# A change to a kernel

A Trainium2 kernel in raw Bass. Each change is traced through the code before it is run; then its result is given, and at the end why.

## The inputs

From the reference program:

~~~python
D_MODEL = 1024
BATCH = 1
SEQ = 1024
DEPTH = 2
DEC_BATCH = 8
DEC_SEQ = 8
PAST_LEN = 4096
PAGE_SIZE = 128
N_META = 16
W_A = D_MODEL // 4
W_B = D_MODEL // 4
W_C = D_MODEL // 2
D_MIX = W_A + W_B + W_C
H_A = 4
BW_A = W_A // H_A
CONV_W = 4
LRU_C = 8.0
HD_B = 64
H_B = W_B // HD_B
LORA_W = 32
LORA_A = 32
GN_EPS = 64e-5
H_C = 8
V_DIM = W_C // H_C
NOPE_DIM = 64
ROPE_DIM = 32
Q_RANK = D_MODEL // 4
KV_RANK = D_MODEL // 4
ROPE_THETA = 10000.0
Q_BLOCK = 128
ATTN_SCALE = (NOPE_DIM + ROPE_DIM) ** -0.5
DN_ALPHA = (2 * DEPTH) ** 0.25
DN_BETA = (8 * DEPTH) ** -0.25
_SEG = (W_A, W_A, W_B, W_B, Q_RANK, KV_RANK, ROPE_DIM, W_C)
D_IN = sum(_SEG)
SPLIT_IDX = tuple(int(i) for i in np.cumsum(_SEG)[:-1])
F32 = jnp.float32
NEG_INF = -1e30
kernel_name = 'hymba_rglru_rwkv7_mla_step'
~~~

The reference program's inputs, by name, type and shape:

~~~text
x_prompt: float32 [1, 1024, 1024]
x_sample: float32 [8, 8, 1024]
cache_ckv: float32 [2, 320, 128, 256]
cache_krope: float32 [2, 320, 128, 32]
state_conv: float32 [2, 8, 3, 256]
state_lru: float32 [2, 8, 256]
state_shift: float32 [2, 8, 256]
state_wkv: float32 [2, 8, 4, 64, 64]
page_table: int32 [8, 32]
meta_tokens: float32 [16, 1024]
w_in: float32 [2, 1024, 2080]
conv_w: float32 [2, 4, 256]
conv_b: float32 [2, 256]
lru_wr: float32 [2, 4, 64, 64]
lru_br: float32 [2, 256]
lru_wi: float32 [2, 4, 64, 64]
lru_bi: float32 [2, 256]
lru_lambda: float32 [2, 256]
rk_mix: float32 [2, 5, 256]
rk_wr: float32 [2, 256, 256]
rk_wk: float32 [2, 256, 256]
rk_wv: float32 [2, 256, 256]
rk_w0: float32 [2, 256]
rk_w1: float32 [2, 256, 32]
rk_w2: float32 [2, 32, 256]
rk_a0: float32 [2, 256]
rk_a1: float32 [2, 256, 32]
rk_a2: float32 [2, 32, 256]
rk_kk: float32 [2, 256]
rk_ka: float32 [2, 256]
rk_rk: float32 [2, 4, 64]
rk_gn_g: float32 [2, 256]
rk_gn_b: float32 [2, 256]
q_norm: float32 [2, 256]
kv_norm: float32 [2, 256]
w_uq: float32 [2, 256, 768]
w_uk: float32 [2, 256, 8, 64]
w_uv: float32 [2, 256, 8, 64]
w_out: float32 [2, 1024, 1024]
ln_g: float32 [2, 1024]
ln_b: float32 [2, 1024]
~~~

## The kernel

This version passes the check below. Parts that the changes do not touch are left out, as marked.

~~~python
from contextlib import ExitStack
import numpy as np
import concourse.bass as bass
from concourse import mybir
F32 = mybir.dt.float32
I32 = mybir.dt.int32
U32 = mybir.dt.uint32
ALU = mybir.AluOpType
ACT = mybir.ActivationFunctionType
AX = mybir.AxisListType.X
P = 128
DEPTH = 2
# ... lines 13 to 16 left out
NB, TS = 8, 8
# ... lines 18 to 20 left out
G = T // NG
GP = TP - 2 * G
WA = 256
CW = 4
LRU_C = 8.0
H_B, HD = 4, 64
# ... lines 27 to 29 left out
R = 256
# ... lines 31 to 42 left out
CH = 32
# ... lines 44 to 48 left out
for _n, _w in (("conv_w", 2 * CW), ("conv_b", 2), ("br", 2), ("bi", 2), ("lam", 2), ("mix", 10),
# ... lines 50 to 53 left out
C_ID, C_MX, C_ME, C_MS, C_MI, C_B32, C_ONE, C_GT, C_CAUS = range(9)
C_SQ = 9 * P
C_ROPE = C_SQ
C_ROW = C_ROPE + T
C_NEW = C_ROW + RT
C_EPS = C_NEW + 2 * TS
# ... lines 60 to 62 left out
def constants():
# ... lines 64 to 75 left out
    for n, m in enumerate(sq):
# ... lines 77 to 146 left out
        def sem(name, per_layer=True):
            if name not in named:
                named[name] = ctx.enter_context(nc.semaphore(name))
                if per_layer:
                    m.layer_sems.append(named[name].num)
            return named[name]
        m.sem = sem
        m.psum = ctx.enter_context(nc.psum_tensor("psum", [P, 8, 512], F32))
        m.bank = [m.psum[:, i, :] for i in range(8)]
# ... lines 156 to 187 left out
def project_block(nc, m):
    sem, layer, const = m.sem, m.layer, m.const
# ... lines 190 to 229 left out
    with nc.Block() as block:
# ... lines 231 to 341 left out
        def _(act):
# ... lines 343 to 345 left out
            nc.scalar.activation(lam[:, 1, :], lam[:, 0, :], ACT.Exp, scale=-1.0).then_inc(s_lam, 1)
            act.wait_ge(s_c8, 1)
            nc.scalar.activation(lam[:, 3, :], lam[:, 2, :], ACT.Ln).then_inc(s_lam, 1)
            for job, i in Z_JOBS:
                name = Z_TILES[i]
                if job == "z":
# ... lines 352 to 354 left out
                    for n in range(NG):
                        src = bank[n][:, 0:G]
                        w = G if n < 2 else GP
                        if name[0] == "g":
                            if (n, i) == (0, Z_TILES.index("g6")):
                                act.wait_ge(s_m2, 2)
                            last = nc.scalar.activation(mixed[:, b, span(n)], src, ACT.Silu)
                        elif name == "kr":
                            last = nc.scalar.copy(kr[64:P, span(n)], bank[n][64:P, 0:G])
                        elif name[:-1] in sq:
                            if (name, n) == ("ckv1", 0):
                                act.wait_ge(s_kr, 1)
                            nc.scalar.copy({"cq": cq, "ckv": ckv}[name[:-1]][:, b, span(n)], src)
                            last = nc.scalar.activation(sq[name[:-1]][:, b, span(n)], src, ACT.Square)
                        else:
# ... lines 370 to 373 left out
                            last = nc.scalar.copy(to[:, b, off + n * G:off + n * G + w], src[:, 0:w])
                            if n == 2:
                                last = nc.scalar.copy(smpl, src[:, GP:G].rearrange("p (s t) -> p s t", s=NB))
# ... lines 377 to 383 left out
                if job == "tanh":
                    act.wait_ge(s_c8, 6)
                    act.wait_ge(s_auxe, 12)
                    for b in range(2):
                        nc.scalar.activation(th[:, b, :], r_sb[:, b, :], ACT.Tanh,
                                             scale=c8[:, 1, b:b + 1]).then_inc(s_tanh, 1)
                if job == "exp":
                    act.wait_ge(s_tanh, 2)
                    for b in range(2):
                        nc.scalar.activation(r_sb[:, b, :], r_sb[:, b, :], ACT.Exp,
                                             scale=c8[:, 0, b:b + 1]).then_inc(s_exp, 1)
# ... lines 395 to 398 left out
                if job == "norm":
                    for n in range(NG):
# ... lines 401 to 404 left out
                        nc.scalar.activation(root[:, k % 2, :], aux[(AUX_AT[job, i] + n) % 2][:, 0:G], ACT.Sqrt,
                                             scale=1.0 / R, bias=const[:, C_EPS:C_EPS + 1]).then_inc(s_auxe, 1)
        @block.vector
        def _(dve):
# ... lines 409 to 429 left out
            for b in range(2):
                dve.wait_ge(s_ze, b + 1)
                for tap in range(CW):
                    w = par(m, "conv_w", 2 * tap + b)
                    for out, src in ((xc[:, b, 0:TP], ua[:, b, tap:tap + TP]),
                                     (smp(xc[:, b, :]), ua_s[b][:, :, tap:tap + TS])):
                        if tap == 0:
                            ins = nc.vector.tensor_scalar(out, src, w, par(m, "conv_b", b), ALU.mult, ALU.add)
                        else:
                            ins = nc.vector.scalar_tensor_tensor(out, src, w, out, ALU.mult, ALU.add)
# ... lines 440 to 466 left out
            for i, name in enumerate(("ckv", "cq")):
# ... lines 468 to 489 left out
BESIDE = {
    "prod": [("low", 1, 0), ("read", -1, 0), ("proj", 1, 0), ("norm", -2, 0)],
    "n2": [("proj", 1, 1), ("lora", 1, 0), ("write", -1, 0)],
    "z1": [("read", -1, 1), ("proj", 1, 2), ("decay", 1, 0), ("centre", -2, 0)],
    "z2": [("write", -1, 1), ("sums", 1, 0), ("finish", -2, 0)],
    "z3": [("read", -1, 2), ("keys_norm", 1, 0)],
    "mid": [("write", -1, 2), ("gate", -2, 0)],
    "zf": [("read", -1, 3), ("unit", 1, 0), ("keys_decay", 1, 0)],
    "wu": [("write", -1, 3), ("out", -1, 0), ("flip", 1, 0)],
    "wt": [("bonus", 1, 0), ("mix", 2, 0)]}
FRONT = [("mix", 0), ("low", 0), ("proj", 0), ("proj", 1), ("proj", 2), ("lora", 0), ("decay", 0), ("sums", 0),
         ("keys_norm", 0), ("unit", 0), ("keys_decay", 0), ("flip", 0), ("bonus", 0)]
RWKV_ORDER = [(f, 0, k) for f, k in FRONT] + [("mix", 1, 0)]
for _t in range(RT + 2):
    for _s in SOLVE:
        RWKV_ORDER += [(_n, _t + _d, _k) for _n, _d, _k in [(_s, 0, 0)] + BESIDE[_s] if 0 <= _t + _d < RT]
def rwkv_weights(m):
    w = Memory()
    w.rkw, w.w1, w.w2 = carve(m.work[:, X_AT + DK * T:], (2, 3, WA), (2, 2 * LORA), (2, WA))
    w.prow, w.s_in = carve(m.work[:, W_AT[1] + 8 * Z_COLS - 8 * Z_AT[Z_LOADS[-2]]:W_AT[0]], (7, WA), (NB, 2, HD))
    return w
def rwkv_block(nc, m):
    sem, layer, const = m.sem, m.layer, m.const
    s_ld = m.s_ld
    m.s_wq, m.s_wk, m.s_wuv = sem("s_wq"), sem("s_wk"), sem("s_wuv")
    s_fold = sem("s_fold")
    s_gnt = sem("s_gnt")
    s_mix = sem("s_mix")
    s_lo1 = sem("s_lo1")
    s_lo1e = sem("s_lo1e")
    s_rkv = sem("s_rkv")
    s_rkve = sem("s_rkve")
    s_lo2 = sem("s_lo2")
    s_lo2e = sem("s_lo2e")
    s_sg = sem("s_sg")
    s_kk = sem("s_kk")
    s_cum = sem("s_cum")
    s_p = sem("s_p2")
    s_sq = sem("s_sq2")
    s_ss = sem("s_ss")
    s_rn = sem("s_rn")
    s_keys = sem("s_keys")
    s_hat = sem("s_hat")
    s_fl = sem("s_fl")
    s_fle = sem("s_fle")
    s_bon = sem("s_bon")
    s_bv = sem("s_bv")
    s_pe = {k: sem("s_pe_" + k) for k in SOLVE}
    s_x = sem("s_x")
    s_pow = {k: sem("s_pow_" + k) for k in ("n2", "n4", "n8")}
    s_turn = {k: sem("s_turn_" + k) for k in ("n2", "n4", "z3")}
    s_akv = sem("s_akv")
    s_z = sem("s_z2")
    s_mid = sem("s_mid")
    s_wu = sem("s_wu")
    s_wte = sem("s_wte")
    s_rd = sem("s_rd")
    s_u = sem("s_u")
    s_wr = sem("s_wr")
    s_state = sem("s_state")
    s_o2 = sem("s_o2")
    s_ob = sem("s_ob")
    s_var = sem("s_var2")
    s_gr = sem("s_gr")
    s_nb = sem("s_nb")
    s_xh = sem("s_xh")
    s_on = sem("s_on")
    s_of = sem("s_of")
# ... lines 558 to 563 stand in the diff
     bbkm, rk, sc4, na, btkt, rt, bk, bv, pc, net, nd, z, n2, n2t, n4, n4t, n8, zt, mid, wu, wt, u, ob, stats,
     mv, nb, xh, on) = carve(
        m.work[:, 0:X_AT + DK * T], (2, 2, 2 * LORA), (1 + NB, 2, HD), (2, 2, HD),
        (2,), (10,), (2, P), (3, 2, P), (2, P), (WA,), (WA,), (3, WA), (2 * WA,), (WA,), (WA,), (4, WA), (WA,), (WA,),
        (2, H_B), (2, WA), (WA,), (H_B,), (2, 2, WA), (2, WA), (WA,), (3, 2, WA), (3, WA),
        (3, 2, P // CH), (H_B, CH), (H_B, CH), (5, H_B, CH), *([(H_B, CH)] * 7), (2, 2, 2 * P), (2, 2 * P),
        (2, P), (WA,), (H_B, 6), (H_B, 4), (H_B,), (WA,), (WA,))
    fm, X = carve(m.work[:, X_AT + DK * T + 2262:], (2, 2, 4 * P), (2, H_B, P))
    ident = const[:, 0:P]
    LOGD = 0.5 * float(np.exp(-0.5))
    C4 = P // CH
    def sqc(n):
        return const[:, n * P:(n + 1) * P]
    mask_x = sqc(C_MX)
    mask_e = const[:, C_ME * P:C_ME * P + CH]
    ident_c = const[:, C_ME * P + CH:C_ME * P + 2 * CH]
    def heads(x):
        return x.rearrange("p (h j) -> p h j", h=H_B)
    def per_head(x):
        return x.rearrange("p (h o) -> p h o", o=1).to_broadcast([P, H_B, HD])
    def flat(x):
        return x.rearrange("p a b -> p (a b)")
    def four(x):
        return x.rearrange("p (o n) -> p o n", o=1).to_broadcast([P, H_B, CH])
    def prm(n):
        return prow[:, n, :]
    def head(hf, p):
        return slice((2 * hf + p) * HD, (2 * hf + p + 1) * HD)
    def rows(c):
        return slice(CH * c, CH * (c + 1))
    NP_CH = -(-TP // CH)
    def chunk(t, c):
        return t * C4 + c if t < RT_P else NP_CH + (t - RT_P) * C4 + c
    def steps(t):
        if t >= RT_P:
            return [range(C4)]
        return [range(c, c + 1) for c in range(C4) if chunk(t, c) < NP_CH]
    def steps_to(t):
        return sum(len(steps(i)) for i in range(t))
    def state_in(q):
        return s_run[:, q % 2] if q < NP_CH else s_in[:, q - NP_CH]
    def state_out(q):
        return s_run[:, (q + 1) % 2] if q < NP_CH - 1 else s_out[:, q - NP_CH + 1]
    def run(stages):
        for stage, t, k in RWKV_ORDER:
            if stage in stages:
                stages[stage](t, k)
    N_LD = 16 * 6
    with nc.Block() as block:
        @block.sync
        def _(sp):
            pw = prompt_weights(m)
            for k in range(2):
                sp.dma_start(pw.wuq[:, k], m.wuq[layer, :, k].rearrange("p (h n) -> p h n", h=H_C)).then_inc(m.s_wq, 16)
            sp.dma_start(pw.wuk, m.wuk[layer]).then_inc(m.s_wk, 16)
            sp.dma_start(pw.wuv, m.wuv[layer]).then_inc(m.s_wuv, 16)
            sp.wait_ge(s_state, steps_to(RT) + 1)
            sp.dma_start(m.o_wkv[layer], s_out).then_inc(s_sto, 16)
            sp.wait_ge(s_sto, 16)
        @block.gpsimd
        def _(pool):
            half = const[:, C_EPS + 1:C_EPS + 2].to_broadcast([P, H_B])
            def keys_norm(t, _):
                pool.wait_ge(s_ss, t + 1)
                nc.gpsimd.tensor_tensor(ss[:, 1, :], ss[:, 0, :], half, ALU.pow).then_inc(s_rn, 1)
            def norm(t, _):
                pool.wait_ge(s_var, t + 1)
                nc.gpsimd.tensor_tensor(mv[:, :, 3], mv[:, :, 2], half, ALU.pow).then_inc(s_gr, 1)
            run({"keys_norm": keys_norm, "norm": norm})
        @block.tensor
        def _(pe):
            bank = m.bank
            def low(t, _):
                pe.wait_ge(s_fold, 1)
                if t >= 1:
                    pe.wait_ge(s_fle, 2 * t)
                for n in range(2):
                    for k in range(2):
                        last = nc.tensor.matmul(bank[7][0:2 * LORA, 0:P], wl[:, n, k, :],
                                                m.ub[:, k, 1 - n + t * P:1 - n + (t + 1) * P],
                                                start=n == 0 and k == 0, stop=n == 1 and k == 1)
                last.then_inc(s_lo1, 1)
            def proj(t, n):
                pe.wait_ge(s_mix, t + 1)
                if t >= 1:
                    pe.wait_ge(s_x, 3 * t - 2)
                if n == 2:
                    pe.wait_ge(s_rkve, 3 * t + 1)
                i = (1, 0, 2)[n]
                for k in range(2):
                    last = nc.tensor.matmul(bank[2 + n % 2][:, 0:WA], xm[:, i, k, :], rkw[:, k, i, :], start=k == 0, stop=k == 1)
                last.then_inc(s_rkv, 1)
            def lora(t, _):
                pe.wait_ge(s_lo1e, t + 1)
                for i in range(2):
                    last = nc.tensor.matmul(bank[7][:, i * WA:(i + 1) * WA], tw[0:LORA + 1, i, :], w2[0:LORA + 1, i, :],
                                            start=True, stop=True)
                last.then_inc(s_lo2, 1)
# ... lines 662 to 669 stand in the diff
                                            sqc(C_B32)[:, 0:P:CH], start=True, stop=True)
                last.then_inc(s_cum, 1)
            def flip(t, _):
                pe.wait_ge(s_keys, t + 1)
                if t >= 3:
                    pe.wait_ge(s_ofe, t - 2)
                for hf in range(2):
                    for i, x in enumerate((na[:, t % 2, 0], rt, btkt[:, 0], btkt[:, 1])):
                        last = nc.tensor.transpose(bank[(7, 2)[hf]][:, i * P:(i + 1) * P], x[:, hf * P:(hf + 1) * P],
                                                   ident)
                    last.then_inc(s_fl, 1)
            def prod(t, _):
                pe.wait_ge(s_fle, 2 * t + 2)
                for hf in range(2):
                    for i in range(2):
                        for c in range(C4):
                            for p in range(2):
                                f = fm[64 * p:64 * p + 64, t % 2, hf]
                                at = hf * P + i * 2 * CH
                                last = nc.tensor.matmul(
                                    bank[2 + p][rows(c), at:at + 2 * CH],
                                    f[:, (2 + i) * P + CH * c:(2 + i) * P + CH * (c + 1)],
                                    f[:, 0:2 * P].rearrange("p (e n) -> p e n", e=2)[:, :, rows(c)],
                                    start=True, stop=True)
                last.then_inc(s_pe["prod"], 1)
            def small(t, bank_, lhs, rhs):
                for g in range(H_B):
                    for c in range(C4):
                        last = nc.tensor.matmul(bank_[rows(c), g * CH:(g + 1) * CH], lhs[rows(c), g, 0:CH],
                                                rhs[rows(c), g, 0:CH], start=True, stop=True)
                return last
            def squares(t, _):
                pe.wait_ge(s_x, 3 * t + 2)
                if t >= 1:
                    pe.wait_ge(s_wu, t)
                    pe.wait_ge(s_wte, t)
                small(t, bank[5], X[:, t % 2], nd).then_inc(s_pe["n2"], 1)
                for hf in range(2):
                    for p in range(2):
                        for c in range(C4):
                            last = nc.tensor.matmul(bank[6][rows(c), head(hf, p)],
                                                    X[rows(c), t % 2, 2 * p + hf, 2 * CH:3 * CH],
                                                    v_sb[rows(c), t % 3, head(hf, p)], start=True, stop=True)
                last.then_inc(s_pe["n2"], 1)
            def z1(t, _):
                pe.wait_ge(s_turn["n2"], t + 1)
                pe.wait_ge(s_pow["n2"], t + 1)
                small(t, bank[5], n2t, n2).then_inc(s_pe["z1"], 1)
                pe.wait_ge(s_x, 3 * t + 3)
                pe.wait_ge(s_akv, t + 1)
                small(t, bank[6], n2, z[:, 0]).then_inc(s_pe["z1"], 1)
            def z2(t, _):
                pe.wait_ge(s_turn["n4"], t + 1)
                pe.wait_ge(s_pow["n4"], t + 1)
                small(t, bank[5], n4t, n4).then_inc(s_pe["z2"], 1)
                pe.wait_ge(s_z, 4 * t + 1)
                small(t, bank[6], n4, z[:, 1]).then_inc(s_pe["z2"], 1)
            def z3(t, _):
                pe.wait_ge(s_pow["n8"], t + 1)
                pe.wait_ge(s_z, 4 * t + 2)
                small(t, bank[6], n8, z[:, 2]).then_inc(s_pe["z3"], 1)
            def middle(t, _):
                pe.wait_ge(s_turn["z3"], t + 1)
                pe.wait_ge(s_x, 3 * t + 1)
                small(t, bank[5], net, zt).then_inc(s_pe["mid"], 1)
            def zf(t, _):
                pe.wait_ge(s_mid, t + 1)
# ... lines 737 to 775 left out
            def write(t, k):
# ... lines 777 to 783 left out
                for i, c in enumerate(steps(t)[k]):
                    if i >= 1:
                        pe.wait_ge(s_wr, chunk(t, c))
                    for hf in range(2):
                        for p in range(2):
                            out = bank[4][64 * p:64 * p + 64, i * P + hf * HD:i * P + (hf + 1) * HD]
                            nc.tensor.matmul(out, bk[rows(c), t % 3, 0, head(hf, p)],
                                             u[rows(c), hf, p * HD:(p + 1) * HD], start=True, stop=False)
                            last = nc.tensor.matmul(out, bk[rows(c), t % 3, 1, head(hf, p)],
                                                    v_sb[rows(c), t % 3, head(hf, p)], start=False, stop=True)
                    last.then_inc(s_wr, 1)
            def out(t, _):
                pe.wait_ge(s_u, steps_to(t + 1))
                for hf in range(2):
                    for i in range(2):
                        for p in range(2):
                            for c in [c for g in steps(t) for c in g]:
                                x = u[rows(c), hf, p * HD:(p + 1) * HD] if i == 0 else \
                                    v_sb[rows(c), t % 3, head(hf, p)]
                                last = nc.tensor.matmul(bank[p][rows(c), P + hf * HD:P + (hf + 1) * HD],
                                                        X[rows(c), t % 2, 2 * p + hf, (2 * i + 1) * CH:(2 * i + 2) * CH],
                                                        x, start=False, stop=i == 1, skip_group_check=True)
                last.then_inc(s_o2, 1)
            def gate(t, _):
                pe.wait_ge(s_on, t + 1)
                pe.wait_ge(s_lo2e, min(t + 4, RT))
                for k in range(2):
                    last = nc.tensor.transpose(bank[7][:, k * P:(k + 1) * P], on[:, k * P:(k + 1) * P], ident)
                last.then_inc(s_of, 1)
            pe.wait_ge(s_ld, N_LD)
            for k in range(2):
                last = nc.tensor.transpose(bank[4][:, k * P:(k + 1) * P], prow[:, 6, k * P:(k + 1) * P], ident)
            last.then_inc(s_gnt, 1)
            run({"low": low, "proj": proj, "lora": lora, "sums": sums, "flip": flip, "prod": prod, "n2": squares,
                 "z1": z1, "z2": z2, "z3": z3, "mid": middle, "zf": zf, "wu": wus, "wt": wts, "read": read,
                 "write": write, "out": out, "gate": gate})
        @block.scalar
        def _(act):
            bank = m.bank
            def low(t, _):
                act.wait_ge(s_lo1, t + 1)
                nc.scalar.activation(tw[0:LORA, 0, :], bank[7][0:LORA, 0:P], ACT.Tanh)
                nc.scalar.copy(tw[0:LORA, 1, :], bank[7][LORA:2 * LORA, 0:P]).then_inc(s_lo1e, 1)
            def proj(t, n):
                act.wait_ge(s_rkv, 3 * t + n + 1)
                if t >= 1 and n < 2:
                    act.wait_ge(s_bon, t)
                if n == 0:
                    nc.scalar.activation(k_sb, bank[2][:, 0:WA], ACT.Copy,
                                         scale=const[:, C_ROW + t:C_ROW + t + 1]).then_inc(s_rkve, 1)
                if n == 1:
                    nc.scalar.copy(r_sb, bank[3][:, 0:WA]).then_inc(s_rkve, 1)
                if n == 2:
                    if t >= 3:
                        act.wait_ge(s_o2, t - 2)
                    nc.scalar.copy(v_sb[:, t % 3], bank[2][:, 0:WA]).then_inc(s_rkve, 1)
            def lora(t, _):
                act.wait_ge(s_lo2, t + 1)
                if t >= 1:
                    act.wait_ge(s_sg, t)
                nc.scalar.activation(wa, bank[7], ACT.Tanh, scale=0.5).then_inc(s_lo2e, 1)
            def sums(t, _):
                act.wait_ge(s_kk, t + 1)
                for h in range(H_B):
                    last = nc.scalar.activation(heads(sqj)[:, h], heads(kk)[:, h], ACT.Square,
                                                accum_out=ss[:, 0, h:h + 1])
                last.then_inc(s_sq, 1)
# ... lines 851 to 858 stand in the diff
            def flip(t, _):
                for hf in range(2):
                    act.wait_ge(s_fl, 2 * t + hf + 1)
                    if t >= 2 and hf == 0:
                        act.wait_ge(s_rd, 2 * steps_to(t - 1))
                    nc.scalar.copy(fm[:, t % 2, hf, :], bank[(7, 2)[hf]]).then_inc(s_fle, 1)
            def bonus_(t, _):
                act.wait_ge(s_bon, t + 1)
                if t >= 3:
                    act.wait_ge(s_on, t - 2)
                for h in range(H_B):
                    last = nc.scalar.activation(heads(bv[:, t % 3])[:, h], heads(v_sb[:, t % 3])[:, h], ACT.Copy,
                                                scale=sc4[:, h:h + 1])
                last.then_inc(s_bv, 1)
            def take(name, after, to, done):
                def stage(t, _):
                    act.wait_ge(s_pe[name], after(t))
                    nc.scalar.copy(flat(to), bank[5][:, 0:P]).then_inc(done, 1)
                return stage
            first_of_two = lambda t: 2 * t + 1
            def squares(t, _):
                act.wait_ge(s_pe["n2"], 2 * t + 1)
                nc.scalar.copy(flat(n2), bank[5][:, 0:P]).then_inc(s_pow["n2"], 1)
                act.wait_ge(s_pe["n2"], 2 * t + 2)
                nc.scalar.copy(na[:, t % 2, 1], bank[6][:, 0:WA]).then_inc(s_akv, 1)
            def wus(t, _):
                act.wait_ge(s_pe["wu"], t + 1)
                if t >= 2:
                    act.wait_ge(s_u, steps_to(t - 1))
                nc.scalar.copy(flat(wu[:, t % 2]), bank[5]).then_inc(s_wu, 1)
            def wts(t, _):
                act.wait_ge(s_pe["wt"], t + 1)
                if t >= 2:
                    act.wait_ge(s_rd, 2 * steps_to(t - 1))
                nc.scalar.copy(wt[:, t % 2], bank[6][:, 0:WA]).then_inc(s_wte, 1)
            def out(t, _):
                act.wait_ge(s_o2, t + 1)
                if t >= 1:
                    act.wait_ge(s_var, t)
                nc.scalar.copy(ob.rearrange("p (f b j) -> p b f j", f=2, b=2),
                               m.psum[:, 0:2, P:2 * P].rearrange("p b (f j) -> p b f j", f=2)).then_inc(s_ob, 1)
            def centre(t, _):
                act.wait_ge(s_nb, t + 1)
                if t >= 1:
                    act.wait_ge(s_on, t)
                for h in range(H_B):
                    last = nc.scalar.activation(heads(xh)[:, h], heads(ob)[:, h], ACT.Identity, scale=mv[:, h, 3:4],
                                                bias=nb[:, h:h + 1])
                last.then_inc(s_xh, 1)
            act.wait_ge(s_ld, N_LD)
            run({"low": low, "proj": proj, "lora": lora, "sums": sums, "flip": flip, "bonus": bonus_, "n2": squares,
                 "z1": take("z1", first_of_two, n4, s_pow["n4"]), "z2": take("z2", first_of_two, n8, s_pow["n8"]),
                 "mid": take("mid", lambda t: t + 1, mid, s_mid), "wu": wus, "wt": wts, "out": out, "centre": centre})
        @block.vector
        def _(dve):
            bank = m.bank
            chain, mark = [0], [0]
            def link(ins):
                chain[0] += 1
                ins.then_inc(s_dve, 1)
                dve.wait_ge(s_dve, chain[0])
            def note(ins):
                chain[0] += 1
                ins.then_inc(s_dve, 1)
                mark[0] = chain[0]
            def noted():
                dve.wait_ge(s_dve, mark[0])
            def gain(i, k):
                a = PF["mix"][0] + 2 * i + k
                return m.pfs[:, a:a + 1]
            def mix(t, _):
                c = t * P
                now, prev = m.ub[:, :, 1 + c:1 + c + P], m.ub[:, :, c:c + P]
                link(nc.vector.tensor_tensor(du, prev, now, ALU.subtract))
                if t >= 1:
                    dve.wait_ge(s_rkv, 3 * t)
                for j, i in enumerate((0, 2, 3)):
                    for k in range(2):
                        last = nc.vector.scalar_tensor_tensor(xm[:, j, k, :], du[:, k, :], gain(i, k), now[:, k, :],
                                                              ALU.mult, ALU.add)
                last.then_inc(s_mix, 1)
            def decay(t, _):
                dve.wait_ge(s_lo2e, t + 1)
                if t >= 1:
                    dve.wait_ge(s_cum, t)
                nc.vector.tensor_scalar(logd, wa[:, 0:WA], 1.0, const[:, C_ROW + t:C_ROW + t + 1], ALU.add, ALU.mult)
                nc.vector.tensor_scalar(sg, wa[:, WA:2 * WA], 1.0, 0.5, ALU.add, ALU.mult).then_inc(s_sg, 1)
                dve.wait_ge(s_rkve, 3 * t + 1)
# ... lines 947 to 952 stand in the diff
                dve.wait_ge(s_sq, t + 1)
                nc.vector.tensor_scalar(ss[:, 0, :], ss[:, 0, :], 1e-24, None, ALU.max).then_inc(s_ss, 1)
                noted()
                note(nc.vector.scalar_tensor_tensor(bbkm[:, 1], bbkm[:, 1], 1.0, k_sb, ALU.add, ALU.mult))
            def unit(t, _):
                dve.wait_ge(s_rn, t + 1)
                dve.wait_ge(s_kk, t + 1)
                link(nc.vector.tensor_tensor(heads(kk), heads(kk), per_head(ss[:, 1, :]), ALU.mult))
                note(nc.vector.tensor_tensor(bbkm[:, 0], kk, sg, ALU.mult))
            def twice(x):
                return x.rearrange("p (o n) -> p o n", o=1).to_broadcast([P, 2, WA])
            def keys_decay(t, _):
                dve.wait_ge(s_p, t + 1)
                if t >= 1:
                    dve.wait_ge(s_fl, 2 * t)
                if t >= 2:
                    dve.wait_ge(s_pe["wu"], t - 1)
                nc.vector.scalar_tensor_tensor(na[:, t % 2, 0], kk, -1.0, dec[:, 2], ALU.mult, ALU.mult)
                nc.vector.tensor_tensor(rt, r_sb, dec[:, 0], ALU.mult)
                noted()
                nc.vector.tensor_tensor(btkt, bbkm, twice(dec[:, 1]), ALU.mult).then_inc(s_keys, 1)
                if t >= 3:
                    dve.wait_ge(s_wr, chunk(t - 2, 0))
                nc.vector.tensor_tensor(bk[:, t % 3], bbkm, twice(dec[:, 3]), ALU.mult).then_inc(s_hat, 1)
            def bonus_(t, _):
                link(nc.vector.tensor_tensor(rk, r_sb, bbkm[:, 1], ALU.mult))
                link(nc.vector.tensor_tensor(rk, rk, prm(4), ALU.mult))
                if t >= 1:
                    dve.wait_ge(s_bv, t)
                nc.vector.tensor_reduce(sc4, heads(rk), AX, ALU.add).then_inc(s_bon, 1)
            def prod(t, _):
                dve.wait_ge(s_pe["prod"], t + 1)
                if t >= 2:
                    dve.wait_ge(s_o2, t - 1)
                both = m.psum[:, 2:4, 0:2 * P].rearrange("p b (f n) -> p b f n", f=2)
                note(nc.vector.tensor_tensor(X[:, t % 2].rearrange("p (b f) n -> p b f n", b=2), both,
                                             mask_x.rearrange("p (a o n) -> p a o n", a=1, o=1)
                                             .to_broadcast([P, 2, 2, P]), ALU.mult))
                if t >= 1:
                    dve.wait_ge(s_pe["mid"], t)
                nc.vector.tensor_tensor(net.rearrange("p (b f) n -> p b f n", b=2), both[:, :, :, 0:CH],
                                        mask_e.rearrange("p (a o n) -> p a o n", a=1, o=1)
                                        .to_broadcast([P, 2, 2, CH]), ALU.mult).then_inc(s_x, 1)
                noted()
                nc.vector.transpose(flat(nd), X[:, t % 2, :, 0:CH]).then_inc(s_x, 1)
                nc.vector.tensor_tensor(z[:, 0], X[:, t % 2, :, 0:CH], four(ident_c), ALU.add).then_inc(s_x, 1)
            def turned(to, src, done):
                nc.vector.transpose(flat(to), flat(src)).then_inc(done, 1)
            def add(zi, name, k):
                dve.wait_ge(s_pe[name], k)
                src = bank[6][:, 0:P].rearrange("p (g n) -> p g n", g=H_B)
                nc.vector.tensor_tensor(z[:, zi + 1], z[:, zi], src, ALU.add).then_inc(s_z, 1)
            def squares(t, _):
                dve.wait_ge(s_pow["n2"], t + 1)
                turned(n2t, n2, s_turn["n2"])
            def z1(t, _):
                dve.wait_ge(s_x, 3 * t + 3)
                dve.wait_ge(s_pow["n4"], t + 1)
                turned(n4t, n4, s_turn["n4"])
                add(0, "z1", 2 * t + 2)
            def z2(t, _):
                dve.wait_ge(s_z, 4 * t + 1)
                add(1, "z2", 2 * t + 2)
            def z3(t, _):
                dve.wait_ge(s_z, 4 * t + 2)
                add(2, "z3", t + 1)
                dve.wait_ge(s_z, 4 * t + 3)
# ... lines 1020 to 1029 left out
                    m.psum[r, 0:2, 0:P].rearrange("p b (f j) -> p b f j", f=2),
                    wu[r, t % 2, :, P:2 * P].rearrange("p f (b j) -> p b f j", b=2), ALU.add).then_inc(s_u, 1)
            def write(t, k):
                if k >= len(steps(t)):
                    return
                n = steps_to(t) + k
                if t >= RT_P:
                    c = (t - RT_P) * C4
                    old = s_in[:, c:c + C4].rearrange("p c h j -> p (c h) j")
                    by = pc[:, t % 3].rearrange("p h (c o) -> p c h o", o=1).to_broadcast([P, C4, 2, HD])
                    link(nc.vector.tensor_tensor(s_in[:, c:c + C4], s_in[:, c:c + C4], by, ALU.mult))
                    dve.wait_ge(s_wr, chunk(t, C4 - 1) + 1)
                    nc.vector.tensor_tensor(s_out[:, 1 + c:1 + c + C4].rearrange("p c h j -> p (c h) j"), old,
                                            bank[4].rearrange("p (c j) -> p c j", j=HD), ALU.add).then_inc(s_state, 1)
                    return
                dve.wait_ge(s_wr, chunk(t, k) + 1)
                q, c = chunk(t, k), steps(t)[k][0]
                for hf in range(2):
                    last = nc.vector.scalar_tensor_tensor(
                        state_out(q)[:, hf, :], state_in(q)[:, hf, :], pc[:, t % 3, hf, c:c + 1],
                        bank[4][:, hf * HD:(hf + 1) * HD], ALU.mult, ALU.add)
                last.then_inc(s_state, 1)
            def norm(t, _):
                dve.wait_ge(s_ob, t + 1)
                for h in range(H_B):
                    last = nc.vector.bn_stats(stats[:, h, :], ob[:, h * HD:(h + 1) * HD])
                link(last)
                for h in range(H_B):
                    last = nc.vector.bn_aggr(mv[:, h, 0:2], stats[:, h, :])
                link(last)
                nc.vector.tensor_scalar(mv[:, :, 2], mv[:, :, 1], GN_EPS, None, ALU.add).then_inc(s_var, 1)
            def centre(t, _):
                dve.wait_ge(s_gr, t + 1)
                nc.vector.scalar_tensor_tensor(nb, mv[:, :, 0], -1.0, mv[:, :, 3], ALU.mult,
                                               ALU.mult).then_inc(s_nb, 1)
            def finish(t, _):
                dve.wait_ge(s_xh, t + 1)
                if t >= 1:
                    dve.wait_ge(s_of, t)
                link(nc.vector.tensor_tensor(on, xh, prm(5), ALU.mult))
                dve.wait_ge(s_bv, t + 1)
                nc.vector.tensor_tensor(on, on, bv[:, t % 3], ALU.add).then_inc(s_on, 1)
            def gate(t, _):
                dve.wait_ge(s_of, t + 1)
                for k in range(2):
                    src = bank[7][:, k * P:(k + 1) * P]
                    if t < RT_P:
                        n = min(P, TP - t * P)
                        y_ = m.mixed[:, 2 + k, t * P:t * P + n]
                        src = src[:, 0:n]
                    else:
                        lo = TP + (t - RT_P) * C4 * TS
                        y_ = m.mixed[:, 2 + k, lo:lo + C4 * TS].rearrange("p (s t) -> p s t", t=TS)
                        src = src.rearrange("p (s t) -> p s t", t=CH)[:, :, 0:TS]
                    last = nc.vector.scalar_tensor_tensor(y_, src, gnb[:, k:k + 1], y_, ALU.add, ALU.mult)
                last.then_inc(s_ofe, 1)
            nc.vector.memset(tw[LORA:LORA + 1, :, :], 1.0)
            nc.vector.memset(s_run[:, 0], 0.0).then_inc(s_state, 1)
            a = PF["mix"][0]
            link(nc.vector.tensor_scalar(rest, m.pfs[:, a:a + 10], -1.0, 1.0, ALU.mult, ALU.add))
            dve.wait_ge(s_ld, N_LD)
            for j, i in enumerate((1, 4)):
                for k in range(2):
                    s = slice(j * LORA, (j + 1) * LORA)
                    nc.vector.tensor_scalar(wl[:, 0, k, s], w1[:, k, s], rest[:, 2 * i + k:2 * i + k + 1], None, ALU.mult)
                    last = nc.vector.tensor_scalar(wl[:, 1, k, s], w1[:, k, s], gain(i, k), None, ALU.mult)
# ... lines 1096 to 1102 stand in the diff
N_FULL = TP // P
LAST = TP - N_FULL * P
PAIRS = H_C // 2
T_ORDER = [7, 0, 6, 1, 5, 2, 4, 3]
STEPS = [(p, t) for p in range(PAIRS - 1) for t in T_ORDER] + [(PAIRS - 1, N_FULL)] + \
        [(PAIRS - 1, t) for t in T_ORDER]
N_STEP = len(STEPS)
FIRST = [N_FULL * p + (p == PAIRS - 1) for p in range(PAIRS)] + [N_STEP]
UNITS_P = [1 if t == N_FULL else 2 for _, t in STEPS]
CHUNKS = [[(0, c) for c in range(N_FULL + 1)] if t == N_FULL else [(h, c) for h in range(2) for c in range(t + 1)]
          for _, t in STEPS]
GROUPS = [[c[a:a + 4] for a in range(0, len(c), 4)] for c in CHUNKS]
START = [("q", 0, 0), ("q", 0, 1), ("q", 0, 2), ("k", 0, 0), ("k", 0, 1), ("k", 0, 2), ("lat", 0, 0),
         ("q", 1, 0), ("q", 1, 1), ("q", 1, 2), ("lat", 1, 0)]
START_BANK = [0, 1, 2, 3, 4, 5, 3, 0, 1, 2, 4]
PIECES = []
for _p in range(PAIRS):
    _h, _s = 2 * (_p + 1), FIRST[_p]
    if _p + 1 < PAIRS:
        PIECES += [(_s, 0, "q", _h, 0), (_s, 1, "q", _h, 1), (_s + 1, 0, "q", _h, 2), (_s + 1, 1, "lat", _h, 0),
                   (_s + 3, 1, "q", _h + 1, 0), (_s + 4, 0, "q", _h + 1, 1), (_s + 4, 1, "q", _h + 1, 2),
                   (_s + 5, 0, "lat", _h + 1, 0), (_s + 5, 1, "k", _p + 1, 0), (_s + 6, 0, "k", _p + 1, 1),
                   (_s + 6, 1, "k", _p + 1, 2)]
    if _p >= 1:
        PIECES += [(_s + 2, 0, "rt", _p - 1, 0), (_s + 2, 1, "norm", _p - 1, 0), (_s + 3, 0, "norm", _p - 1, 1)]
PIECES += [(FIRST[PAIRS - 1] + 3, 1, "turn8", 0, 0), (N_STEP, 1, "rt", PAIRS - 1, 0),
           (N_STEP + 1, 0, "norm", PAIRS - 1, 1), (N_STEP + 1, 1, "norm", PAIRS - 1, 0)]
PIECES.sort(key=lambda x: (x[0], x[1]))
JOBS = START + [x[2:] for x in PIECES]
JOB_AT = {x[0:2]: len(START) + j for j, x in enumerate(PIECES)}
ON_ACT = [sum(1 for x in JOBS[:j] if x[0] in ("q", "k", "lat", "rt")) for j in range(len(JOBS) + 1)]
ON_DVE = [sum(1 for x in JOBS[:j] if x[0] in ("q", "norm", "turn8")) for j in range(len(JOBS) + 1)]
def prompt_weights(m):
    w = Memory()
    w.wuk, w.wuq, w.wuv = carve(m.work[:, PW_AT:], (2, H_C * NOPE), (2, H_C, P), (2, H_C * VD))
    return w
def prompt_block(nc, m):
    sem, layer, const = m.sem, m.layer, m.const
    s_wq, s_wk, s_wuv = m.s_wq, m.s_wk, m.s_wuv
    s_wt = sem("s_wt")
    m.s_pg = [sem(f"s_pg{i}") for i in range(RING)]
    s_v = sem("s_v")
    s_ve = sem("s_ve")
    s_krc = sem("s_krc")
    s_j = sem("s_j")
    s_ja = sem("s_ja")
    s_jd = sem("s_jd")
    s_qr = sem("s_qr")
    m.s_qrep = sem("s_qrep")
    s_s = sem("s_s")
    s_max = sem("s_max")
    s_p = sem("s_p")
    s_pt = sem("s_pt")
    s_pte = sem("s_pte")
    s_o = sem("s_o")
    s_oe = sem("s_oe")
    s_r = sem("s_r")
    s_dve = sem("s_dve3")
    pw = prompt_weights(m)
    wuq, wuk, wuv = pw.wuq, pw.wuk, pw.wuv
    val, kt, qt, pr, pT, rope_t, q8, q8r, o8, turned, mx, sm, rsum, rinv, rs8 = carve(
        m.work[:, 0:WUKT_AT], (RT_P, H_C * VD), (2, 2, T), (2, 2, T),
        (2, 2 * N_FULL * P), (2, 2 * N_FULL * P), (G,), (2, H_C * LAST), (H_C * LAST,), (H_C * VD,), (P,), (4,), (1,),
        (2, 2 * N_FULL), (2, 2 * N_FULL), (2,))
    wukT = at(m.work, WUKT_AT, H_C, R)
    rT = turned[0:2 * N_FULL]
# ... lines 1169 to 1188 left out
    with nc.Block() as block:
# ... lines 1190 to 1207 left out
        def _(pe):
# ... lines 1209 to 1273 left out
            def turn(i, g):
# ... lines 1275 to 1278 left out
                for n, (u, c) in enumerate(GROUPS[i][g]):
# ... lines 1280 to 1309 left out
            for t, (lo, n) in enumerate(Q_TILES):
# ... lines 1311 to 1324 left out
            for i in slots():
                if i < N_STEP:
                    p = STEPS[i][0]
                    if i == FIRST[p]:
                        ready = max(j for j, x in enumerate(JOBS) if x[0] in ("q", "k", "lat") and
# ... lines 1330 to 1351 left out
        def _(act):
# ... lines 1353 to 1372 left out
            def soften(i, u):
# ... lines 1374 to 1376 left out
                nc.scalar.activation(pr[:, i % 2, u * N_FULL * P:u * N_FULL * P + keys(i)], scores_of(i, u), ACT.Exp,
                                     bias=mx[:, 2 * (i % 2) + u:2 * (i % 2) + u + 1], scale=SCALE,
# ... lines 1379 to 1414 left out
        def _(dve):
# ... lines 1416 to 1434 left out
            def norm(j, p, half):
                last = max(i for i, x in enumerate(STEPS) if x[0] == p and x[1] // 4 == half)
# ... lines 1437 to 1452 left out
            def totals(p):
                last = max(i for i, x in enumerate(STEPS) if x[0] == p)
# ... lines 1455 to 1510 left out
TURN_AT = {_j: _i for _i, _j in enumerate(TURNS)}
# ... lines 1512 to 1523 left out
def sample_block(nc, m):
    sem, layer, const = m.sem, m.layer, m.const
# ... lines 1526 to 1571 left out
    with nc.Block() as block:
# ... lines 1573 to 1688 left out
        def _(act):
# ... lines 1690 to 1694 left out
            for u in range(NU):
                nc.scalar.activation(pown[:, u, :], pown[:, u, :], ACT.Exp, bias=negm[:, u:u + 1], scale=SCALE,
# ... lines 1697 to 1699 left out
            def exps(n):
# ... lines 1701 to 1704 left out
                nc.scalar.activation(pr.rearrange("p (j a n) -> p a j n", j=KEYS, a=SW),
                                     m.psum[:, 0:SW, 0:KEYS * CH].rearrange("p a (j n) -> p a j n", j=KEYS), ACT.Exp,
                                     bias=neg, scale=SCALE, accum_out=lsum[:, n:n + 1]).then_inc(s_e, 1)
                nc.scalar.activation(alpha[:, n:n + 1], before(n), ACT.Exp, bias=neg, scale=-1.0).then_inc(s_al, 1)
# ... lines 1709 to 1799 left out
def output_block(nc, m):
    sem, layer, const = m.sem, m.layer, m.const
# ... lines 1802 to 1828 left out
    with nc.Block() as block:
        @block.sync
        def _(sp):
            for t, (lo, n) in enumerate(TOK_TILES):
# ... lines 1833 to 1847 left out
        def _(pe):
# ... lines 1849 to 1859 left out
            for t, (lo, n) in enumerate(TOK_TILES):
# ... lines 1861 to 1873 left out
        def _(act):
            for t, (lo, n) in enumerate(TOK_TILES if more else []):
# ... lines 1876 to 1881 left out
        def _(pool):
            for t, (lo, n) in enumerate(TOK_TILES):
# ... lines 1884 to 1890 left out
        def _(dve):
# ... lines 1892 to 1897 left out
            for t, (lo, n) in enumerate(TOK_TILES):
# ... lines 1899 to 1917 left out
                link(nc.vector.tensor_scalar(h[0:n, b, :], h[0:n, b, :], mv[0:n, b, 0:1], mv[0:n, b, 3:4],
                                             ALU.subtract, ALU.mult))
                nc.vector.tensor_tensor(h[0:n, b, :], h[0:n, b, :], lnr[0:n, 0, :], ALU.mult).then_inc(s_gain, 1)
BLOCKS = [project_block, rwkv_block, prompt_block, sample_block, output_block]
def kernel(**inputs):
# ... lines 1923 to 1942 left out
    def lru(i):
        w = _np.zeros((P, 2, 2, P), f32)
        for g, name in enumerate(("lru_wr", "lru_wi")):
# ... lines 1946 to 1998 left out
    conv = r["o_conv"].transpose(0, 3, 4, 2, 1).reshape(L, 1 + NB, CW - 1, WA)
    lru_h = r["o_lru"].transpose(0, 3, 2, 1).reshape(L, 1 + NB, WA)
    shift = r["o_shift"].transpose(0, 3, 2, 1).reshape(L, 1 + NB, WA)
# ... lines 2002 to 2008 left out
~~~

## The check

Each version is built for the chip and then run in the instruction-level simulator with its race detector on. The run must end, and the outputs must be finite and agree with the reference within bounds. A version can fail by a data race, a semaphore race, a deadlock, NaN or inf, wrong values, a read of memory that it has not written, or a refusal by the build. The simulator fills memory that was never written with NaN and refuses most reads of bytes that still belong to an earlier tile. The race detector takes semaphore waits and drains, with what follows from them, as order. Queue order serves between TensorE's matmuls and transposes, except in the row-tile case below; on another engine it does not order a compute instruction's write after an earlier compute instruction's read, whatever the distance. It also counts as data races, when nothing orders them, two engines on one PSUM bank and 32-partition quadrant, reads included; two matmuls from different row tiles of one tiling mode into one bank and quadrant; and two Pool instructions in which different Q7 cores both read or both write the same 16 partitions, the cores being counted from each operand's start partition. A wait on an engine's compute instruction covers its earlier compute instructions. Most reads of SBUF or PSUM bytes last written under another tensor's name are refused, padding included.

## Change 1, to the kernel above

~~~diff
--- before.py
+++ after.py
@@ -558,6 +558,7 @@
     s_ofe = sem("s_ofe")
     s_dve = sem("s_dve2")
     s_sto = sem("s_sto2")
+    s_strict = sem("s_strict")
     rw = rwkv_weights(m)
     rkw, w1, w2, prow, s_in = rw.rkw, rw.w1, rw.w2, rw.prow, rw.s_in
     (wl, s_out, s_run, gnb, rest, du, xm, tw, r_sb, k_sb, v_sb, wa, sg, logd, dec, kk, sqj, ss,
@@ -662,8 +663,8 @@
             def sums(t, _):
                 pe.wait_ge(s_sg, t + 1)
                 pe.wait_ge(s_rkve, 3 * t + 3)
-                for i, c in enumerate((C_MI, C_MS, C_GT)):
-                    nc.tensor.matmul(bank[2 + i // 2][:, (i % 2) * WA:(i % 2 + 1) * WA], sqc(c), logd,
+                for i, c in enumerate((C_MI, C_GT)):
+                    nc.tensor.matmul(bank[2 + i][:, 0:WA], sqc(c), logd,
                                      start=True, stop=True)
                 for k in range(2):
                     last = nc.tensor.matmul(bank[3][:, WA + 4 * k:WA + 4 * k + 4], logd[:, k * P:(k + 1) * P],
@@ -851,8 +852,9 @@
                 act.wait_ge(s_cum, t + 1)
                 if t >= 1:
                     act.wait_ge(s_hat, t)
-                for i, (src, sign) in enumerate(((bank[2][:, 0:WA], -1.0), (bank[2][:, 0:WA], 1.0),
-                                                 (bank[2][:, WA:2 * WA], -1.0), (bank[3][:, 0:WA], -1.0))):
+                nc.scalar.activation(dec[:, 3, :], bank[3][:, 0:WA], ACT.Exp, scale=-LOGD)
+                act.wait_ge(s_strict, t + 1)
+                for i, src, sign in ((2, dec[:, 2, :], -1.0), (0, bank[2][:, 0:WA], -1.0), (1, bank[2][:, 0:WA], 1.0)):
                     nc.scalar.activation(dec[:, i, :], src, ACT.Exp, scale=sign * LOGD)
                 nc.scalar.activation(pc[:, t % 3], bank[3][:, WA:WA + 8].rearrange("p (k c) -> p k c", k=2), ACT.Exp,
                                      scale=-LOGD).then_inc(s_p, 1)
@@ -947,6 +949,9 @@
                 if t >= 1:
                     dve.wait_ge(s_sq, t)
                 nc.vector.tensor_tensor(kk, k_sb, prm(2), ALU.mult).then_inc(s_kk, 1)
+            def sums(t, _):
+                dve.wait_ge(s_cum, t + 1)
+                nc.vector.tensor_tensor(dec[:, 2], bank[2][:, 0:WA], logd, ALU.subtract).then_inc(s_strict, 1)
             def keys_norm(t, _):
                 dve.wait_ge(s_sg, t + 1)
                 note(nc.vector.scalar_tensor_tensor(bbkm[:, 1], sg, -1.0, prm(3), ALU.add, ALU.mult))
@@ -1096,7 +1101,7 @@
             last.then_inc(s_fold, 1)
             dve.wait_ge(s_gnt, 1)
             nc.vector.tensor_copy(gnb, bank[4][:, 0:2 * P:P])
-            run({"mix": mix, "decay": decay, "keys_norm": keys_norm, "unit": unit, "keys_decay": keys_decay,
+            run({"mix": mix, "sums": sums, "decay": decay, "keys_norm": keys_norm, "unit": unit, "keys_decay": keys_decay,
                  "bonus": bonus_, "prod": prod, "n2": squares, "z1": z1, "z2": z2, "z3": z3, "zf": zf, "read": read,
                  "write": write, "norm": norm, "centre": centre, "finish": finish, "gate": gate})
 Q_TILES = [(t * P, min(P, TP - t * P)) for t in range(RT_P)]
~~~

### Trace

1. The diff, hunk by hunk.
- Hunk 1: adds the semaphore `s_strict`.
- Hunk 2: TensorE `sums` drops the `C_MS` matmul. `C_MI` goes to `bank[2][:, 0:256]`, `C_GT` to `bank[3][:, 0:256]`.
- Hunk 3: the ScalarE stage that fills `dec` (its `def` line is not printed) writes `dec[:, 3]` from bank 3, waits on `s_strict`, runs an in-place `Exp` on `dec[:, 2]`, then writes `dec[:, 0]`, `dec[:, 1]` from bank 2 and `pc` from bank 3.
- Hunk 4: new VectorE `sums`: waits on `s_cum`, reads bank 2 and `logd`, writes `dec[:, 2]`, increments `s_strict`.
- Hunk 5: registers `sums` in VectorE's `run` table.

2. Order of the stages. `RWKV_ORDER` places, for tile t+1 beside solve tile t: `decay` (z1), `sums` (z2), `keys_norm` (z3), `keys_decay` (zf), `flip` (wu), `bonus` (wt). `FRONT` has the same order for t = 0. On VectorE, `sums(t)` follows `decay(t)` and precedes `keys_norm(t)`. ScalarE's printed `run` table has no `keys_decay` key; the `dec` lines sit after `last.then_inc(s_sq, 1)` of `sums`, so they read as the tail of ScalarE's `sums`.

3. Placement of the matmuls. Before: i = 0 gave bank 2 columns 0:256, i = 2 gave `bank[2 + 1]` columns 0:256. After: the same two places. The two small matmuls write bank 3 columns 256:264 with `start=True`. The Trainium skill, page "PSUM — Partial Sum Buffer", states that a first matmul clears the written-bits of its bank and not the data; every matmul here is a whole group, so nothing is lost. Does anyone read the now unwritten `bank[2][:, 256:512]`? `flip` writes all four 128-column blocks of bank 2 before copying, and `prod` uses 0:256. No reader remains.

4. Values. `C_MI` and `C_MS` are built in lines that are left out. The old reader took `exp(-LOGD * strict)` for `dec[:, 2]`; the new one takes `exp(-LOGD * (inclusive - logd))`, with sign -1.0 kept. If the names mean inclusive and strict sums within a chunk, the two agree on each partition. `dec[:, 0]` keeps -1.0, `dec[:, 1]` keeps +1.0, `dec[:, 3]` keeps bank 3 and -1.0.

5. Legality. The subtract has one PSUM input and one SBUF input, all [128, 256] fp32, output in SBUF, on VectorE. The PSUM page allows one PSUM tensor input. No SBUF or PSUM growth. One more semaphore; the total cannot be formed, since `sem` calls are left out.

6. `s_strict` counts. One increment per tile, one wait for `t + 1`: t = 0 waits 1, t = 4 waits 5, t = RT-1 waits RT. A single incrementer on one queue, and increment t+2 needs `s_cum >= t + 2`, each count having one source. `sem` appends it to `m.layer_sems` by default; the clearing code is left out.

7. Deadlock? VectorE now blocks on `s_cum >= t + 1` in the z2 slot. TensorE `sums(t)` needs `s_sg >= t + 1`, from VectorE `decay(t)`, earlier in its queue, and `s_rkve >= 3t + 3`, from ScalarE `proj(t, 2)`, earlier in the list. ScalarE blocks on `s_strict`, whose producer stands at the same list position; VectorE's earlier stages wait on stages earlier in the same list, including `take("z1")` and TensorE `z2`. No cycle forms.

8. Bank conflicts. After `s_cum >= t + 1`, ScalarE reads bank 3 while VectorE reads bank 2: different banks. ScalarE's bank 2 reads come after `act.wait_ge(s_strict, t + 1)`, which fires on completion of the subtract. The `pc` read of bank 3 meets no VectorE access. Earlier VectorE reads of banks 2 and 3 in `prod(t - 1)` precede it in the queue, and TensorE `proj(t)` already waited `s_x >= 3t - 2`. The next TensorE write to bank 2 is `flip(t)`, behind `s_keys >= t + 1`, a later VectorE instruction that covers the subtract and itself followed `s_p >= t + 1`.

9. VectorE read of `logd`, after its write. `decay(t)` writes `logd` without an increment. The next instruction carries `s_sg`; TensorE waits `s_sg >= t + 1`, covering the earlier write, and then raises `s_cum`, which `sums(t)` waits on. Ordered through the chain.

10. Next write of `logd`, after the new read. `decay(t + 1)` writes `logd` on the same engine; queue order does not serve. Its waits: `s_cum >= t + 1` covers only TensorE's reads. `dve.wait_ge(s_lo2e, t + 2)` waits on ScalarE `lora(t + 1)`, in the n2 slot, after ScalarE `sums(t)` with its wait on `s_strict >= t + 1`. Also `keys_decay(t)` on VectorE has `dve.wait_ge(s_p, t + 1)`, and `s_p` comes from the `pc` instruction issued after that wait. For t = 0: `keys_decay(0)` is in `FRONT`, `decay(1)` in round 0. Both chains close it.

11. New VectorE write of `dec[:, 2]`, after earlier accesses. At t = 0 the bytes are written first by the subtract; earlier users of that part of `m.work` lie in the previous block, as do those of `dec[:, 0]`. For t >= 1 the earlier accesses are ScalarE's in-place `Exp` of t-1, covered by `s_p >= t` in `keys_decay(t - 1)`, and the VectorE read `scalar_tensor_tensor(na[...], kk, -1.0, dec[:, 2], ...)` in `keys_decay(t - 1)`. That read is on the same engine and needs a wait. The new stage has no `s_hat` wait. Is there another? `bonus_(t - 1)` follows in the wt slot: `link(nc.vector.tensor_tensor(rk, r_sb, bbkm[:, 1], ALU.mult))` increments `s_dve` and VectorE waits on it, which covers its earlier instructions. With t = 1: `keys_decay(0)`, `bonus(0)` in `FRONT`, `sums(1)` in round 0. With t = RT-1: `bonus(RT-2)` in round RT-3, `sums(RT-1)` in round RT-2. The `link` wait stands between each pair. A second chain: `flip(t - 1)` waits `s_keys >= t`, and `s_cum` of tile t comes later from TensorE.

12. ScalarE accesses. `dec[:, 3]` is written after `s_hat >= t`, as are `dec[:, 0]` and `dec[:, 1]`; `s_hat` is on the last reader of `keys_decay(t - 1)`. The in-place `Exp` reads and writes exactly the same elements after `s_strict`. Its neighbours touch other rows of `dec`. `s_p` stays on the last instruction and covers the four before it, so `keys_decay(t)` sees finished values. No wait went away with the removed matmul.

13. Weighing. No step reaches a fault. The riskiest new access is the VectorE write of `dec[:, 2]` over the previous tile's read on the same engine, closed by the `link` wait in `bonus_`; next is the `logd` read, closed by `dve.wait_ge(s_p, t + 1)`. What remains open is the unseen masks on padded rows and the semaphore total. The forecast is a pass.

Verdict before the run: it passes the check (chance of passing: 88 in 100).

### Result

The version passed the check. It also gave the right result on a Trainium2 chip.

## Why change 1 passed

A near version failed with a data race:

~~~text
PsumBankConflict: PSUM bank conflict (core 0): Activation READ(psum) and the earlier DVE READ(psum) both use PSUM bank 2, partitions 0-31, and nothing orders them: the earlier instruction is DVE instruction #99 and engine Activation is only synchronized with DVE instructions through #98.
Prior Instruction I-5623 : DVE TensorTensor wait:S[s_cum]>=1 out=[dt.float32@work_set+5772:[[31800, 128], [1, 256]]] in=[dt.float32@psum_set+1024:[[4096, 128], [1, 256]], dt.float32@work_set+5004:[[31800, 128], [1, 256]]] op=AluOpType.subtract  update:S[s_strict]++1
[cut]
~~~

From that version to this one:

~~~diff
--- before.py
+++ after.py
@@ -853,9 +853,8 @@
                 if t >= 1:
                     act.wait_ge(s_hat, t)
-                for i, src, sign in ((0, bank[2][:, 0:WA], -1.0), (1, bank[2][:, 0:WA], 1.0),
-                                     (3, bank[3][:, 0:WA], -1.0)):
+                nc.scalar.activation(dec[:, 3, :], bank[3][:, 0:WA], ACT.Exp, scale=-LOGD)
+                act.wait_ge(s_strict, t + 1)
+                for i, src, sign in ((2, dec[:, 2, :], -1.0), (0, bank[2][:, 0:WA], -1.0), (1, bank[2][:, 0:WA], 1.0)):
                     nc.scalar.activation(dec[:, i, :], src, ACT.Exp, scale=sign * LOGD)
-                act.wait_ge(s_strict, t + 1)
-                nc.scalar.activation(dec[:, 2, :], dec[:, 2, :], ACT.Exp, scale=-LOGD)
                 nc.scalar.activation(pc[:, t % 3], bank[3][:, WA:WA + 8].rearrange("p (k c) -> p k c", k=2), ACT.Exp,
                                      scale=-LOGD).then_inc(s_p, 1)
~~~

The new VectorE `sums` reads `bank[2][:, 0:WA]` as soon as `s_cum >= t + 1`, the same count that releases ScalarE's `dec` stage, which also reads bank 2. The deciding rule is in the Trainium skill, page "PSUM — Partial Sum Buffer": two engines on one bank and quadrant at once collide, read against read included, and the readers can get wrong data. The message applies the same rule.

In this version ScalarE reads only bank 3 before `act.wait_ge(s_strict, t + 1)`. Its two bank 2 reads, for `dec[:, 0]` and `dec[:, 1]`, come after that wait, and `s_strict` is raised by the subtract itself.

The near version had those two reads before the wait. Its message names the prior access as I-5623, the subtract with `wait:S[s_cum]>=1` and `update:S[s_strict]++1`, so t = 0. Its input `psum_set+1024` is 2 × 512, bank 2. ScalarE was ordered only through DVE instruction #98 while the subtract is #99. The ScalarE instruction is cut from the message; it is likely the first `Exp` of the loop, into `dec[:, 0]`.

Before the change ScalarE's bank 2 reads needed no such wait, since VectorE had no `sums` stage reading that bank.

The trace in hindsight. Step 8 decided it, closing bank 2 with `act.wait_ge(s_strict, t + 1)`. Step 13 ranked the `dec[:, 2]` write and the `logd` read as riskiest, while the near version broke at bank 2.

Step 3 holds: ScalarE `flip` copies all 512 columns of bank 2, but only after TensorE `flip` has written them, so no reader of the stale columns remains.

Step 1 is false in "its `def` line is not printed": lines 851 to 858 all stand in the diff, so the `dec` lines directly follow `last.then_inc(s_sq, 1)` under ScalarE's printed `def sums(t, _)`, as step 2 read them. Steps 4, 5 and 6 rested on left-out lines. The pass and the chip run settle those doubts: the masks, padded rows, semaphore total and clearing.

To carry over. When a change adds a second engine as reader of a PSUM bank and 32-partition quadrant released by the same TensorE semaphore, check that one engine's reads there stand after a wait that covers the other engine's reads; read against read collides too.
